# Explicit instruction ordering for weight splitting, the gate chain and the output-projection-to-MLP transition

A Trainium2 kernel in Tile, reviewed for correctness before it was run.

## The reference

~~~python
import jax, jax.numpy as jnp
from jax import lax
import numpy as np
D_MODEL = 1024
BATCH = 1
SEQ = 512
DEPTH = 1
GRID_W = 64
CTX_LEN = 256
HEAD_DIM = 64
ATTN_Q_HEADS = 8
ATTN_KV_HEADS = 2
ATTN_GROUP = ATTN_Q_HEADS // ATTN_KV_HEADS
WINDOW = 128
ATTN_BLOCK = 128
ROPE_BASE = 10000.0
DN_HEADS = 8
DN_HEAD_DIM = 64
CONV_W = 3
CHUNK = 64
N_DIR = 2
D_FF = 4 * D_MODEL
EPS = 1e-6
NEG_INF = -1e30
ATTN_WIDTH = ATTN_Q_HEADS * HEAD_DIM
KV_WIDTH = ATTN_KV_HEADS * HEAD_DIM
DN_WIDTH = DN_HEADS * DN_HEAD_DIM
IN_SPLITS = (ATTN_WIDTH, KV_WIDTH, KV_WIDTH, DN_WIDTH, DN_WIDTH, DN_WIDTH, DN_WIDTH,
             N_DIR * DN_HEADS, N_DIR * DN_HEADS, D_MODEL, D_MODEL)
IN_WIDTH = 4 * DN_WIDTH + ATTN_WIDTH + 2 * KV_WIDTH + 2 * N_DIR * DN_HEADS + 2 * D_MODEL
kernel_name = "hybrid_swa_gdn_dit_layer"
def rms_norm(x, g):
    xf = x.astype(jnp.float32)
    return xf * lax.rsqrt(jnp.mean(xf * xf, axis=-1, keepdims=True) + EPS) * g.astype(jnp.float32)
def l2_normalize(x):
    return x * lax.rsqrt(jnp.sum(x * x, axis=-1, keepdims=True) + EPS)
def split_cols(p):
    offsets = [int(o) for o in np.cumsum(IN_SPLITS)[:-1]]
    return jnp.split(p, offsets, axis=-1)
def axial_rope(x, row, col):
    half = HEAD_DIM // 2
    n_freq = half // 2
    freqs = ROPE_BASE ** (-jnp.arange(n_freq, dtype=jnp.float32) / n_freq)
    def rot(xh, pos):
        ang = pos.astype(jnp.float32)[:, None] * freqs
        cos = jnp.cos(ang)[None, :, None, :]
        sin = jnp.sin(ang)[None, :, None, :]
        x1, x2 = xh[..., :n_freq], xh[..., n_freq:]
        return jnp.concatenate([x1 * cos - x2 * sin, x1 * sin + x2 * cos], axis=-1)
    return jnp.concatenate([rot(x[..., :half], row), rot(x[..., half:], col)], axis=-1)
def centred_short_conv(x, w):
    pad = CONV_W // 2
    T = x.shape[1]
    xp = jnp.pad(x, ((0, 0), (pad, CONV_W - 1 - pad), (0, 0)))
    y = sum(xp[:, tap:tap + T] * w[tap] for tap in range(CONV_W))
    return jax.nn.silu(y)
def gated_delta_chunked(q, k, v, g_log, beta, s0):
    B, T, H, dk = q.shape
    n = T // CHUNK
    def chunks(a):
        return jnp.moveaxis(a.reshape((B, n, CHUNK, H) + a.shape[3:]), 3, 1)
    qc, kc, vc = chunks(q), chunks(k), chunks(v)
    gc, bc = chunks(g_log), chunks(beta)
    G = jnp.cumsum(gc, axis=-1)
    idx = jnp.arange(CHUNK)
    strict = idx[:, None] > idx[None, :]
    incl = idx[:, None] >= idx[None, :]
    diff = G[..., :, None] - G[..., None, :]
    dec_strict = jnp.where(strict, jnp.exp(jnp.where(strict, diff, 0.0)), 0.0)
    dec_incl = jnp.where(incl, jnp.exp(jnp.where(incl, diff, 0.0)), 0.0)
    kk = jnp.einsum('bhnid,bhnjd->bhnij', kc, kc)
    t_mat = jnp.eye(CHUNK, dtype=jnp.float32) + bc[..., :, None] * dec_strict * kk
    eG = jnp.exp(G)
    w_mat = lax.linalg.triangular_solve(t_mat, (bc * eG)[..., None] * kc, left_side=True, lower=True,
                                        unit_diagonal=True)
    u_v = lax.linalg.triangular_solve(t_mat, bc[..., None] * vc, left_side=True, lower=True,
                                      unit_diagonal=True)
    intra = dec_incl * jnp.einsum('bhnid,bhnjd->bhnij', qc, kc)
    q_dec = eG[..., None] * qc
    g_last = G[..., -1]
    k_tail = jnp.exp(g_last[..., None] - G)[..., None] * kc
    def step(S, xs):
        w_c, uv_c, qd_c, intra_c, kt_c, gl_c = xs
        u = uv_c - jnp.einsum('bhck,bhkv->bhcv', w_c, S)
        o = jnp.einsum('bhck,bhkv->bhcv', qd_c, S) + jnp.einsum('bhij,bhjv->bhiv', intra_c, u)
        S = jnp.exp(gl_c)[..., None, None] * S + jnp.einsum('bhck,bhcv->bhkv', kt_c, u)
        return S, o
    xs = tuple(jnp.moveaxis(a, 2, 0) for a in (w_mat, u_v, q_dec, intra, k_tail, g_last))
    s_final, o = lax.scan(step, s0, xs)
    o = jnp.transpose(o, (1, 0, 3, 2, 4)).reshape(B, T, H, v.shape[-1])
    return o, s_final
def bidir_delta(q, k, v, g, beta, s0_f, s0_b):
    o_f, s_f = gated_delta_chunked(q, k, v, g[:, :, 0], beta[:, :, 0], s0_f)
    flip = lambda a: jnp.flip(a, axis=1)
    o_b, s_b = gated_delta_chunked(flip(q), flip(k), flip(v), flip(g[:, :, 1]), flip(beta[:, :, 1]), s0_b)
    return o_f + flip(o_b), s_f, s_b
def window_ctx_attention(q, k, v, k_ctx, v_ctx, sink):
    B, S = q.shape[:2]
    L = k_ctx.shape[1]
    nb = S // ATTN_BLOCK
    qb = q.reshape(B, nb, ATTN_BLOCK, ATTN_KV_HEADS, ATTN_GROUP, HEAD_DIM)
    def band(a):
        ap = jnp.pad(a, ((0, 0), (ATTN_BLOCK, ATTN_BLOCK), (0, 0), (0, 0)))
        ap = ap.reshape(B, nb + 2, ATTN_BLOCK, ATTN_KV_HEADS, HEAD_DIM)
        return jnp.concatenate([ap[:, :-2], ap[:, 1:-1], ap[:, 2:]], axis=2)
    kb, vb = band(k), band(v)
    blk = jnp.arange(nb)[:, None, None]
    qpos = blk * ATTN_BLOCK + jnp.arange(ATTN_BLOCK)[None, :, None]
    kpos = (blk - 1) * ATTN_BLOCK + jnp.arange(3 * ATTN_BLOCK)[None, None, :]
    valid = (jnp.abs(qpos - kpos) <= WINDOW) & (kpos >= 0) & (kpos < S)
    scale = HEAD_DIM ** -0.5
    s_loc = jnp.einsum('bnqgrd,bnkgd->bngrqk', qb, kb) * scale
    s_loc = jnp.where(valid[None, :, None, None], s_loc, NEG_INF)
    s_ctx = jnp.einsum('bnqgrd,bkgd->bngrqk', qb, k_ctx) * scale
    s_sink = jnp.broadcast_to(sink.reshape(ATTN_KV_HEADS, ATTN_GROUP)[None, None, :, :, None, None],
                              s_loc.shape[:-1] + (1,))
    p = jax.nn.softmax(jnp.concatenate([s_loc, s_ctx, s_sink], axis=-1).astype(jnp.float32), axis=-1)
    n_loc = 3 * ATTN_BLOCK
    o = (jnp.einsum('bngrqk,bnkgd->bnqgrd', p[..., :n_loc], vb)
         + jnp.einsum('bngrqk,bkgd->bnqgrd', p[..., n_loc:n_loc + L], v_ctx))
    return o.reshape(B, S, ATTN_WIDTH)
def ctx_self_attention(q, k, v, sink):
    B, L = q.shape[:2]
    qg = q.reshape(B, L, ATTN_KV_HEADS, ATTN_GROUP, HEAD_DIM)
    s = jnp.einsum('bqgrd,bkgd->bgrqk', qg, k) * HEAD_DIM ** -0.5
    s_sink = jnp.broadcast_to(sink.reshape(ATTN_KV_HEADS, ATTN_GROUP)[None, :, :, None, None], s.shape[:-1] + (1,))
    p = jax.nn.softmax(jnp.concatenate([s, s_sink], axis=-1).astype(jnp.float32), axis=-1)
    o = jnp.einsum('bgrqk,bkgd->bqgrd', p[..., :L], v)
    return o.reshape(B, L, ATTN_WIDTH)
def trunk_layer(x, ctx, c, c_ctx, w_ada, b_ada, g_norm1, w_in, q_norm_g, k_norm_g, attn_sink, conv_w,
                a_log, dt_bias, dn_norm_g, w_br_attn, w_br_dn, w_out, g_norm2, w_mlp1, w_mlp2, update_ctx):
    B, S = x.shape[:2]
    L = ctx.shape[1]
    rows = S // GRID_W
    row = jnp.broadcast_to(jnp.arange(rows)[:, None], (rows, GRID_W)).reshape(-1)
    col = jnp.broadcast_to(jnp.arange(GRID_W)[None, :], (rows, GRID_W)).reshape(-1)
    mod = jax.nn.silu(c.astype(jnp.float32)) @ w_ada + b_ada
    mod_c = jax.nn.silu(c_ctx.astype(jnp.float32)) @ w_ada + b_ada
    sh1, sc1, gt1, sh2, sc2, gt2 = [m[:, None] for m in jnp.split(mod, 6, axis=-1)]
    csh1, csc1, cgt1, csh2, csc2, cgt2 = jnp.split(mod_c, 6, axis=-1)
    h = rms_norm(x, g_norm1) * (1.0 + sc1) + sh1
    hc = rms_norm(ctx, g_norm1) * (1.0 + csc1) + csh1
    aq, ak, av, dq, dk, dv, dz, da, db, ga, gd = split_cols(h @ w_in)
    caq, cak, cav, cdq, cdk, cdv, cdz, cda, cdb, cga, cgd = split_cols(hc @ w_in)
    def heads(a, n_heads):
        return a.reshape(a.shape[0], a.shape[1], n_heads, HEAD_DIM)
    q_a = axial_rope(rms_norm(heads(aq, ATTN_Q_HEADS), q_norm_g), row, col)
    k_a = axial_rope(rms_norm(heads(ak, ATTN_KV_HEADS), k_norm_g), row, col)
    v_a = heads(av, ATTN_KV_HEADS)
    k_ac = rms_norm(heads(cak, ATTN_KV_HEADS), k_norm_g)
    v_ac = heads(cav, ATTN_KV_HEADS)
    y_attn = window_ctx_attention(q_a, k_a, v_a, k_ac, v_ac, attn_sink)
    def dn_inputs(pq, pk, pv, pa, pb):
        qkv = centred_short_conv(jnp.concatenate([pq, pk, pv], axis=-1), conv_w)
        q_d, k_d, v_d = jnp.split(qkv, 3, axis=-1)
        q_d = l2_normalize(heads(q_d, DN_HEADS)) * DN_HEAD_DIM ** -0.5
        k_d = l2_normalize(heads(k_d, DN_HEADS))
        v_d = heads(v_d, DN_HEADS)
        T = pq.shape[1]
        beta = jax.nn.sigmoid(pb.reshape(pb.shape[0], T, N_DIR, DN_HEADS))
        g = -jnp.exp(a_log) * jax.nn.softplus(pa.reshape(pa.shape[0], T, N_DIR, DN_HEADS) + dt_bias)
        return q_d, k_d, v_d, g, beta
    s_zero = jnp.zeros((B, DN_HEADS, DN_HEAD_DIM, DN_HEAD_DIM), jnp.float32)
    o_dc, s_cf, s_cb = bidir_delta(*dn_inputs(cdq, cdk, cdv, cda, cdb), s_zero, s_zero)
    o_dl, _, _ = bidir_delta(*dn_inputs(dq, dk, dv, da, db), s_cf, s_cb)
    def merge(y_a, o_d, z, gate_a, gate_d):
        y_d = (rms_norm(o_d, dn_norm_g) * jax.nn.silu(heads(z, DN_HEADS))).reshape(z.shape)
        y = jax.nn.sigmoid(gate_a) * (y_a @ w_br_attn) + jax.nn.sigmoid(gate_d) * (y_d @ w_br_dn)
        return y @ w_out
    def mlp(s, shift, scale_m):
        hm = rms_norm(s, g_norm2) * (1.0 + scale_m) + shift
        return jnp.square(jax.nn.relu(hm @ w_mlp1)) @ w_mlp2
    x_new = x.astype(jnp.float32) + gt1 * merge(y_attn, o_dl, dz, ga, gd)
    x_new = x_new + gt2 * mlp(x_new, sh2, sc2)
    if update_ctx:
        q_ac = rms_norm(heads(caq, ATTN_Q_HEADS), q_norm_g)
        y_attn_c = ctx_self_attention(q_ac, k_ac, v_ac, attn_sink)
        ctx = ctx.astype(jnp.float32) + cgt1 * merge(y_attn_c, o_dc, cdz, cga, cgd)
        ctx = ctx + cgt2 * mlp(ctx, csh2, csc2)
    return x_new, ctx
def setup_inputs(seed: int = 0) -> dict:
    key = jax.random.key(seed)
    ks = jax.random.split(key, 24)
    f32 = jnp.float32
    nrm = lambda k, shape, s: jax.random.normal(k, shape, f32) * s
    dt = jnp.exp(jax.random.uniform(ks[12], (DEPTH, N_DIR, DN_HEADS), f32, np.log(1e-3), np.log(1e-1)))
    return {
        "x": nrm(ks[0], (BATCH, SEQ, D_MODEL), 1.0),
        "c": nrm(ks[1], (BATCH, D_MODEL), 1.0),
        "ctx": nrm(ks[2], (BATCH, CTX_LEN, D_MODEL), 1.0),
        "c_ctx": nrm(ks[3], (D_MODEL,), 1.0),
        "w_ada": nrm(ks[4], (DEPTH, D_MODEL, 6 * D_MODEL), 0.5 * D_MODEL ** -0.5),
        "b_ada": nrm(ks[5], (DEPTH, 6 * D_MODEL), 0.02),
        "g_norm1": 1.0 + nrm(ks[6], (DEPTH, D_MODEL), 0.1),
        "w_in": nrm(ks[7], (DEPTH, D_MODEL, IN_WIDTH), D_MODEL ** -0.5),
        "q_norm_g": 1.0 + nrm(ks[8], (DEPTH, HEAD_DIM), 0.1),
        "k_norm_g": 1.0 + nrm(ks[9], (DEPTH, HEAD_DIM), 0.1),
        "attn_sink": nrm(ks[10], (DEPTH, ATTN_Q_HEADS), 0.5),
        "conv_w": nrm(ks[11], (DEPTH, CONV_W, 3 * DN_WIDTH), CONV_W ** -0.5),
        "a_log": jnp.log(jax.random.uniform(ks[13], (DEPTH, N_DIR, DN_HEADS), f32, 1.0, 16.0)),
        "dt_bias": dt + jnp.log(-jnp.expm1(-dt)),
        "dn_norm_g": 1.0 + nrm(ks[14], (DEPTH, DN_HEAD_DIM), 0.1),
        "w_br_attn": nrm(ks[15], (DEPTH, ATTN_WIDTH, D_MODEL), ATTN_WIDTH ** -0.5),
        "w_br_dn": nrm(ks[16], (DEPTH, DN_WIDTH, D_MODEL), DN_WIDTH ** -0.5),
        "w_out": nrm(ks[17], (DEPTH, D_MODEL, D_MODEL), D_MODEL ** -0.5),
        "g_norm2": 1.0 + nrm(ks[18], (DEPTH, D_MODEL), 0.1),
        "w_mlp1": nrm(ks[19], (DEPTH, D_MODEL, D_FF), D_MODEL ** -0.5),
        "w_mlp2": nrm(ks[20], (DEPTH, D_FF, D_MODEL), D_FF ** -0.5),
    }
def reference(x, c, ctx, c_ctx, w_ada, b_ada, g_norm1, w_in, q_norm_g, k_norm_g, attn_sink, conv_w,
              a_log, dt_bias, dn_norm_g, w_br_attn, w_br_dn, w_out, g_norm2, w_mlp1, w_mlp2):
    out_dtype = x.dtype
    for layer in range(DEPTH):
        x, ctx = trunk_layer(x, ctx, c, c_ctx, w_ada[layer], b_ada[layer], g_norm1[layer], w_in[layer],
                             q_norm_g[layer], k_norm_g[layer], attn_sink[layer], conv_w[layer],
                             a_log[layer], dt_bias[layer], dn_norm_g[layer], w_br_attn[layer],
                             w_br_dn[layer], w_out[layer], g_norm2[layer], w_mlp1[layer], w_mlp2[layer],
                             update_ctx=layer < DEPTH - 1)
    return x.astype(out_dtype)
_drawn_inputs = setup_inputs
def setup_inputs(seed=0):
    import zlib
    import numpy as np
    out = dict(_drawn_inputs(seed))
    spreads = {}
    factors = {'ctx': 3.959,
     'g_norm1': 2.722,
     'q_norm_g': 8.0,
     'k_norm_g': 8.0,
     'attn_sink': 8.0,
     'dn_norm_g': 5.387}
    for name, (base, spread) in spreads.items():
        noise = np.random.default_rng([zlib.crc32(name.encode()), seed]).standard_normal(out[name].shape)
        drawn = base * np.exp(spread * noise) if base else spread * noise
        out[name] = __import__('jax').numpy.asarray(drawn.astype(out[name].dtype))
    for name, factor in factors.items():
        out[name] = (out[name] * factor).astype(out[name].dtype)
    return out
~~~

## The kernel before

This version passed the check below.

Parts that the change does not touch are left out, as marked.

~~~python
import numpy as np
from contextlib import ExitStack
import concourse.bass as bass
import concourse.tile as tile
from concourse import mybir
from concourse._compat import with_exitstack
F32 = mybir.dt.float32
F32R = mybir.dt.float32r
BF16 = mybir.dt.bfloat16
AF = mybir.ActivationFunctionType
ALU = mybir.AluOpType
AX = mybir.AxisListType
PSUM = bass.MemoryType.PSUM
NU = 167
NWR, NWS = 4, 2
FILL = 144, 36, 36, (8, 7, 3)
INV = 2, 12, 18, 0
QTS = 7, 5, 4, 7, 3, 6, 10, 7
CO = 1
LEAD = 1
ATT = 32
NHALF = 3
CTXAT = 3
CTXS = {3: (), 4: (0,), 5: (1, 2, 3), 6: (4, 5), 7: (6, 7)}
WARM = 3, 3
NONES = 16
AHEAD = 2
LATE = 12
HPAUSE = 2
FPAUSE, CPAUSE = 12, 16
NPL = ()
WEARLY = 0
ND1 = 3
NGD = 5
P = 128
D = 1024
KT = D // P
SEQ = 512
CTX = 256
TOK = SEQ + CTX
HD = 64
NH = 8
CH = 64
HC = CH // 2
NCC = CTX // CH
NCL = SEQ // CH
NC_ = NCC + NCL
WINDOW = 128
EPS = 1e-6
NEG = -1e30
SET_L, SET_E, SET_S = "natural_log_exp_and_others", "exp_and_others", "silu_and_others"
TABLES = {AF.Ln: [SET_L], AF.Exp: [SET_L, SET_E], AF.Tanh: [SET_E, SET_S], AF.Silu: [SET_S]}
T_AK, T_AV, T_AQ = 0, 1, 2
T_DK, T_DV, T_DQ, T_DZ = 6, 10, 14, 18
T_GA, T_GD = 22, 30
N_IN = 38
# ... lines 57 to 81 left out
def tile_layer(ctx: ExitStack, tc: tile.TileContext, I: dict, out: bass.AP, dbg=None):
    nc = tc.nc
    V, A, G, PE = nc.vector, nc.scalar, nc.gpsimd, nc.tensor
    base = -(-nc._sbuf_addr_for_side("left") // 32) * 32
    nc.alloc_sbuf_tensor("arena", [P, NU * 256], F32, side="left")
    const = ctx.enter_context(tc.tile_pool(name="const", bufs=1))
    sb = ctx.enter_context(tc.tile_pool(name="sb", bufs=1))
    ps = ctx.enter_context(tc.tile_pool(name="ps", bufs=1, space=PSUM))
# ... lines 90 to 94 left out
    psum = ps.tile([P, 8 * 512], F32, name="banks")
    banks = Arena(lambda o, n: psum[:, o:o + n], 512, 8)
    def small(shape, name, dt=F32, bufs=4, tag=None):
        return sb.tile(shape, dt, tag=tag or name, bufs=bufs, name=nm(name))
    alloc, bank = mem.get, lambda n=1: banks.get(n * 512)
    def cload(key, shape, dt=F32):
        t = const.tile(list(shape), F32, name=f"c_{key}")
# ... lines 102 to 111 left out
    def act(out_, in_, func, **kw):
        sets = TABLES.get(func)
        if sets and actg["set"] not in sets:
            head = A.preload_act_table_set(sets[0])
            for o in actg["ops"]:
                tc.add_manual_dep(head.ins, o.name, nosync, reason="table sets")
            actg.update(set=sets[0], head=head.ins, ops=[head.ins])
        r = A.activation(out_, in_, func, **kw)
        if sets:
            tc.add_manual_dep(r.ins, actg["head"].name, nosync, reason="table sets")
# ... lines 122 to 125 left out
    ones = const.tile([P, P], F32, name="ones")
    V.memset(ones, 1.0)
    epsc = const.tile([P, 1], F32, name="epsc")
    V.memset(epsc, EPS)
    epsc4 = const.tile([P, 1], F32, name="epsc4")
    V.memset(epsc4, 4 * EPS)
    onec = const.tile([P, 1], F32, name="onec")
# ... lines 133 to 138 left out
    qgs = const.tile([P, 1], F32, name="qgs")
# ... lines 140 to 147 left out
    nsink = const.tile([P, 8], F32, name="nsink")
    V.tensor_scalar(nsink, sink, -1.0, None, op0=ALU.mult)
    def split(src, hi, lo, eng=None):
        A.activation(r32(hi), src, AF.Copy)
        return (eng or V).tensor_tensor(r32(lo), src, hi, op=ALU.subtract)
# ... lines 153 to 158 left out
    V.memset(scb.ap, 0.0)
    act(scond[:, :, 0:2], cc, AF.Silu)
    bada1 = const.tile([P, KT], F32, name="bada1")
    V.tensor_scalar(bada1, bada[:, 8:16], 1.0, None, op0=ALU.add)
    line = [None]
    def pm(*args, **kw):
        m = PE.matmul(*args, **kw)
        if line[0]:
            tc.add_manual_dep(m.ins, line[0].ins.name, nosync, reason="front in order")
        line[0] = m
        return m
    ordered = [False]
    def mo(*args, **kw):
        return (pm if ordered[0] else PE.matmul)(*args, **kw)
    wbs, rps = [], []
    def wada(kt):
        if kt < 4:
            wbs.append(alloc(2048))
        nc.sync.dma_start(out=wbs[kt % 4].ap, in_=I["wada1"][kt])
    def strip(kt):
        if kt < 2:
            rps.append(banks.get(512, True))
        rp_ = rps[kt % 2]
        wb = wbs[kt % 4]
        for half in range(2):
            for g in range(4):
                k = half * 4 + g
                pm(rp_[32 * g:32 * g + 32, :256], scond[:, k], wb[:, k * 256:(k + 1) * 256],
                   start=(half == 0), stop=(half == 1))
        if kt < 4:
# ... lines 189 to 191 left out
    def warm(kt, n):
        for _ in range(n):
            pm(rps[kt % 2][:, 384:512], ones, ones, start=True, stop=True)
    xs_, cs_ = alloc(8 * SEQ), alloc(8 * CTX)
    ebufs = [alloc(1024) for _ in range(8)]
    for k2 in range(KT // 2):
        nc.sync.dma_start(out=xs_[:, k2 * 1024:(k2 + 1) * 1024], in_=I["xT"][k2])
    def wfetch(src, n=KT):
        raw = sb.tile([P, KT, P], F32, tag="wr", bufs=NWR, name=nm("wr"))[:, :n]
        nc.sync.dma_start(out=raw, in_=src)
        return raw
    raws = []
    for kt in range(4):
        wada(kt)
        raws.append(wfetch(I["win"][T_DK + kt]))
    modA = const.tile([P, KT, 2], F32, name="modA")
    modS = const.tile([P, KT, 2], F32, name="modS")
    row_ = {}
    def columns(kt):
        rp_ = rps[kt % 2]
        rb_ = alloc(256)
        row_[kt] = A.activation(rb_.ap, rp_[:, :256], AF.Copy)
        mp = rp_[:, 256:260].rearrange("p (h n) -> p h n", h=2)
        for half in range(2):
            pm(mp[:, half, :], rb_[:, half * P:(half + 1) * P], prm[:, 184:186], start=True, stop=True)
        rb_.free()
        V.tensor_scalar(modA[:, kt, :], mp[:, 0, :], bada1[:, kt:kt + 1], g1[:, kt:kt + 1], op0=ALU.add, op1=ALU.mult)
        V.tensor_scalar(modS[:, kt, :], mp[:, 1, :], bada[:, kt:kt + 1], None, op0=ALU.add)
        if kt > KT - 3:
            rp_.free()
    def wload(src, n=KT, bufs=None, raw=None, late=False):
        raw = wfetch(src, n) if raw is None else raw
        if bufs:
            hi, lo = (b.ap.rearrange("p (k c) -> p k c", k=KT) for b in bufs)
        else:
            hi, lo = (sb.tile([P, KT, P], F32, tag=t, bufs=NWS, name=nm(t))[:, :n] for t in ("wh", "wl"))
        h = A.activation(r32(hi), raw, AF.Copy)
        if len(early) < 4:
            tc.add_manual_dep(h.ins, row_[len(early)].ins.name, nosync, reason="behind its row")
        if hold:
            tc.add_manual_dep(h.ins, hold[0].ins.name, nosync, reason="behind the latents")
        if late:
            A.activation(r32(lo), hi, AF.Copy, scale=-1.0)
            G.dma_start(out=r32(lo), in_=src, accum_op=ALU.add)
        else:
            V.tensor_tensor(r32(lo), raw, hi, op=ALU.subtract)
        return r32(hi), r32(lo)
    early, hold = [], []
    def load_early():
        i = len(early)
        early.append((wload(I["win"][T_DK + i], bufs=ebufs[2 * i:2 * i + 2], raw=raws[i]), bank()))
    xt = [xs_[:, k * SEQ:(k + 1) * SEQ] for k in range(KT)]
    ct_ = [cs_[:, k * CTX:(k + 1) * CTX] for k in range(KT)]
    rstd = alloc(768)
    rx, rc = rstd[:, :512], rstd[:, 512:768]
    def squares(src, nt, n):
        for i in range(nt):
            b = alloc(1024)
            A.activation(b.ap, src[:, i * 1024:(i + 1) * 1024], AF.Square)
            w = 512
            while w >= n:
                V.tensor_tensor(b[:, :w], b[:, :w], b[:, w:2 * w], op=ALU.add)
                w //= 2
            yield b
    def rms(sq, nt, n, r, mm):
        ss = bank()
        for i, b in enumerate(sq):
            mm(ss[:, :n], ones, b[:, :n], start=(i == 0), stop=(i == nt - 1))
            b.free()
        act(r, ss[:, :n], AF.Ln, bias=epsc, scale=1.0 / D)
        ss.free()
        act(r, r, AF.Exp, scale=-0.5)
    rms(squares(xs_, 4, SEQ), 4, SEQ, rx, PE.matmul)
    strip(0)
# ... lines 266 to 274 left out
    def ab_strips(ab, hs, s):
        for g in range(4):
            m = pm(ab[32 * g:32 * g + 32], wab[:, 4 * s + g], hs[g][0].ap, start=(s == 0), stop=(s == 1))
            tc.add_manual_dep(m.ins, hs[-1][1].ins.name, nosync, reason="strips together")
        for _ in range(4):
            hs.pop(0)[0].free()
    def mm3(acc, w, xs, start=True, stop=True, ks=None, mm=PE.matmul):
        ks = list(range(len(xs))) if ks is None else ks
        n = len(ks)
        for i, k in enumerate(ks):
            xhi, xlo = xs[i]
            mm(acc, w[0][:, k, :], xhi, start=(start and i == 0), stop=False)
            mm(acc, w[0][:, k, :], xlo, start=False, stop=False)
            mm(acc, w[1][:, k, :], xhi, start=False, stop=(stop and i == n - 1))
    def modulate(t, src, r, sc, sh, hi, lo, eng=V, last=False):
        V.scalar_tensor_tensor(t, src, sc, r, op0=ALU.mult, op1=ALU.mult)
        A.activation(r32(hi), t, AF.Identity, bias=sh)
        m = eng.scalar_tensor_tensor(r32(lo), t, sh, hi, op0=ALU.add, op1=ALU.subtract)
        return (r32(hi), r32(lo)) if not last else m
    H, HCb = alloc(8 * 1024, True), alloc(8 * 512, True)
    hx, hc = [], []
    def context(kt):
        t = alloc(256)
        o = kt * 512
        hc.append(modulate(t.ap, ct_[kt], rc, modA[:, kt, 1:2], modS[:, kt, 1:2],
                           HCb[:, o:o + 256], HCb[:, o + 256:o + 512]))
        tc_.append((t, A.activation(t.ap, t.ap, AF.Identity, bias=modS[:, kt, 1:2])))
    def latent(kt):
        t = alloc(512)
        o = kt * 1024
        hx.append(modulate(t.ap, xt[kt], rx, modA[:, kt, 0:1], modS[:, kt, 0:1],
                           H[:, o:o + 512], H[:, o + 512:o + 1024]))
        lt[kt] = t
    def whole(kt):
        t = lt.pop(kt)
        h = alloc(512)
        m = A.activation(h.ap, t.ap, AF.Identity, bias=modS[:, kt, 0:1])
        if kt + 1 < KT:
            tc.add_manual_dep(m.ins, row_[kt + 1].ins.name, nosync, reason="behind the next row")
        tx.append((h, m))
        t.free()
    lt = {}
# ... lines 317 to 443 left out
    Q = [b.ap.rearrange("p (b j t) -> p b j t", b=4, j=4) for b in Qb]
    KH, KLo = [alloc(768, True), alloc(768, True)], [alloc(768, True), alloc(768, True)]
    VS = alloc(1536, True)
# ... lines 447 to 449 left out
    def k_attn(acc):
# ... lines 451 to 453 left out
        for src, o in ((t[:, :512], slice(0, 512)), (t2[:, :CTX], slice(512, 768))):
            for kv, r in enumerate(own):
                A.activation(r32(KH[kv][r, o]), src[r], AF.Copy)
                V.tensor_tensor(r32(KLo[kv][r, o]), src[r], KH[kv][r, o], op=ALU.subtract)
        for kv, r in enumerate(own):
            nc.scalar.dma_start(out=KH[kv][own[1 - kv]], in_=KH[kv][r])
        t.free()
        t2.free()
    def v_attn(acc):
        raw = alloc(768)
        A.activation(raw.ap, acc[:, :768], AF.Copy)
        acc.free()
        pt = bank(2)
        for j in range(6):
            PE.transpose(pt[:, j * P:(j + 1) * P], raw[:, j * P:(j + 1) * P], ident)
        raw.free()
        p3, v3_ = pt[:, :768].rearrange("p (b c) -> p b c", b=6), VS.ap.rearrange("p (b c) -> p b c", b=6)
        for kv, r in enumerate(own):
            o = 128 * kv
            hi, lo = v3_[:, :, o + 64 * kv:o + 64 * kv + 64], v3_[:, :, o + 64 * (1 - kv):o + 64 * (1 - kv) + 64]
            split(p3[:, :, r], hi, lo)
        pt.free()
    def q_attn(acc, j):
# ... lines 477 to 483 left out
    def span(qb):
        b0, b1 = max(qb - 1, 0), min(qb + 1, 3)
        nb = b1 - b0 + 1
        return b0, b1, nb, nb * P + CTX
    def scores(qb, kv):
        b0, b1, nb, n = span(qb)
# ... lines 490 to 492 left out
        pkd[qb, kv] = probs, pks = [], []
        st = small([P, 4, 4], "st", bufs=4)
        nsk = nsink[:, kv * 4:kv * 4 + 4]
        for j in range(4):
            qa = r32(Q[kv][:, qb, j, :])
            if nb == 2:
                s = bank()
                loc, sv = s[:, :nl], s.ap
                both = lambda t: r32(t.rearrange("p (s k) -> p s k", k=2 * P)[:, b0 // 2:3:2 - b0 // 2])
                PE.matmul(sv, qa, both(KH[kv].ap), start=True, stop=False)
                PE.matmul(sv, qa, both(KLo[kv].ap), start=False, stop=False)
            else:
                s = bank(2)
                loc, cx, sv = s[:, l0:512], s[:, 512:768], s[:, l0:768]
                PE.matmul(loc, qa, r32(KH[kv][:, ks]), start=True, stop=False)
                PE.matmul(cx, qa, r32(KH[kv][:, 512:]), start=True, stop=False)
                PE.matmul(loc, qa, r32(KLo[kv][:, ks]), start=False, stop=False)
                PE.matmul(cx, qa, r32(KLo[kv][:, 512:]), start=False, stop=True)
            if qb > 0:
                PE.matmul(loc[:, :P], identb, maskb[:, 0, :], start=False, stop=(qb == 3))
            if qb < 3:
                PE.matmul(loc[:, nl - P:], identb, maskb[:, 1, :], start=False, stop=True)
            V.tensor_reduce(st[:, 0, j:j + 1], sv, axis=AX.X, op=ALU.max)
            V.tensor_scalar(st[:, 1, j:j + 1], st[:, 0, j:j + 1], -1.0, nsk[:, j:j + 1], op0=ALU.mult, op1=ALU.min)
            if j % 2 == 0:
                pks.append(alloc(2 * n))
            p = pks[-1][:, j % 2 * n:(j % 2 + 1) * n]
            act(p, sv, AF.Exp, bias=st[:, 1, j:j + 1], accum_out=st[:, 2, j:j + 1])
            s.free()
            probs.append(p)
            if j < 3:
                yield
        V.tensor_tensor(st[:, 3], st[:, 1], nsk, op=ALU.subtract)
        act(st[:, 3], st[:, 3], AF.Exp)
        V.tensor_tensor(st[:, 2], st[:, 2], st[:, 3], op=ALU.add)
        V.reciprocal(st[:, 2], st[:, 2])
        pkd[qb, kv] += (st,)
        yield
    yab = {}
    def outputs(qb, kv):
        b0, b1, nb, n = span(qb)
        probs, pks = pkd[qb, kv][:2]
        pv = bank()
        cols = [b0 + b for b in range(nb)] + [4, 5]
        prev = None
        def values(at, ph, last):
            m = len(at)
            for y, b in enumerate(ph):
                for x, i in enumerate(at):
                    v = r32(VS[:, cols[i] * 256 + kv * P:cols[i] * 256 + (kv + 1) * P])
                    PE.matmul(pv.ap, v, r32(b[:, x * 512:x * 512 + 512]), start=(i == y == 0),
                              stop=(last and x == m - 1 and y == 1))
            for b in ph:
                b.free()
# ... lines 547 to 564 left out
        ya, r = yab[qb], own[kv]
        A.activation(ya[r], pv[own[1 - kv]], AF.Copy)
        V.tensor_tensor(ya[r], ya[r], pv[r], op=ALU.add)
        pv.free()
        st = pkd.pop((qb, kv))[2]
        rb = bank()
        for j in range(4):
            PE.transpose(rb[:, j * P:(j + 1) * P], st[:, 2, j:j + 1].broadcast_to([P, P]), ident)
        V.tensor_tensor(ya[r], ya[r], rb[r], op=ALU.mult)
        rb.free()
# ... lines 575 to 579 left out
        done = [0] * len(work)
        while True:
            left = [(d / n, i) for i, (d, (_, n)) in enumerate(zip(done, work)) if d < n]
            if not left:
                break
            i = min(left)[1]
            next(work[i][0], None)
            done[i] += 1
    def conv(y, acc, ci):
        n = y.shape[-1]
        w = [cw[:, 3 * ci + j:3 * ci + j + 1] for j in range(3)]
        a = A.activation(y, acc, AF.Copy, scale=w[1])
        b = V.scalar_tensor_tensor(y[:, 1:], acc[:, :n - 1], w[0], y[:, 1:], op0=ALU.mult, op1=ALU.add)
        c = V.scalar_tensor_tensor(y[:, :n - 1], acc[:, 1:], w[2], y[:, :n - 1], op0=ALU.mult, op1=ALU.add)
        return a, b, c
    def silu2(y, x):
        t = alloc(x.shape[-1])
        act(t.ap, x, AF.Tanh, scale=0.5)
        V.scalar_tensor_tensor(y, t.ap, 1.0, x, op0=ALU.add, op1=ALU.mult)
        t.free()
    def l2n(y, scale, parts, eps, squares=True):
        n = parts[-1][1]
        t = alloc(n)
        if squares:
            A.activation(t.ap, y, AF.Square)
        else:
            V.tensor_tensor(t.ap, y, y, op=ALU.mult)
        for lo, hi in parts:
            ss = bank()
            PE.matmul(ss[:, :hi - lo], bones, t[:, lo:hi], start=True, stop=True)
            act(t[:, lo:hi], ss[:, :hi - lo], AF.Ln, bias=eps)
            ss.free()
        act(t.ap, t.ap, AF.Exp, scale=-0.5)
        if scale == 1.0:
            V.tensor_tensor(y, y, t.ap, op=ALU.mult)
        else:
            V.scalar_tensor_tensor(y, y, scale, t.ap, op0=ALU.mult, op1=ALU.mult)
        t.free()
    def kv_tile(ti, ci, dst):
# ... lines 619 to 623 left out
    nega = const.tile([32, 1], F32, name="nega")
    act(nega, alog[0:32], AF.Exp)
    V.tensor_scalar(nega, nega, -1.0, None, op0=ALU.mult)
    convs = []
    def early_tile(q):
        w, acc = early[q]
        ctx_ = bank()
        a, b, c = conv(kT[q][:, :SEQ], acc.ap, 4 + q)
        if convs:
            tc.add_manual_dep(a.ins, convs[-1][0].ins.name, nosync, reason="tiles in turn")
            tc.add_manual_dep(b.ins, convs[-1][1].ins.name, nosync, reason="tiles in turn")
        convs.append((a, c))
        acc.free()
        acc = ctx_
        mm3(acc[:, :CTX], w, hc, mm=pm)
        conv(kT[q][:, SEQ:TOK], acc[:, :CTX], 4 + q)
        acc.free()
    early_tile(0)
    four = const.tile([P, 32], F32, name="four")
    V.tensor_reduce(four, ident.rearrange("p (g i) -> p i g", g=4), axis=AX.X, op=ALU.add)
    gb = alloc(TOK)
    t, t2 = alloc(TOK), alloc(TOK)
    mx, be = t2[0:32], gb[32:64]
    for src, cols in ((abx, slice(0, SEQ)), (abc, slice(SEQ, TOK))):
        A.activation(t[:, cols], src[:, :cols.stop - cols.start], AF.Copy)
        src.free()
    abs_ = bank(2)
    for cols in (slice(0, SEQ), slice(SEQ, TOK)):
        pm(abs_[0:32, cols], four, t[:, cols], start=True, stop=True)
    ad = t[0:32]
    A.activation(ad, abs_[0:32, :TOK], AF.Identity, bias=dtb[0:32])
    abs_.free()
    early_tile(1)
    V.scalar_tensor_tensor(mx, ad, -1.0, ad, op0=ALU.mult, op1=ALU.max)
    act(mx, mx, AF.Exp, scale=-1.0)
    act(mx, mx, AF.Ln, bias=onec[0:32])
    V.scalar_tensor_tensor(mx, ad, 0.0, mx, op0=ALU.max, op1=ALU.add)
    V.tensor_scalar(gb[0:32], mx, nega, None, op0=ALU.mult)
    act(be, ad, AF.Exp, scale=-1.0)
    act(be, be, AF.Ln, bias=onec[32:64])
    be_ = act(be, be, AF.Exp, scale=-1.0)
    t.free()
    t2.free()
    early_tile(2)
    early_tile(3)
    hold.append(convs[-1][0])
    for b in ebufs:
        b.free()
    for q in range(4):
        act(kT[q].ap, kT[q].ap, AF.Silu)
    def col(c):
        return SEQ + c * CH if c < NCC else (c - NCC) * CH
    NM = NC_ * 4
# ... lines 677 to 684 left out
    gtok = const.tile([P, 2, NM], F32, name="gtok")
    btok = const.tile([P, 2, NM], F32, name="btok")
# ... lines 687 to 689 left out
    gsp = const.tile([P, 2, 2, NM], F32, name="gsp")
    l2 = split(gtok, gsp[:, 0], gsp[:, 1])
    for n in range(2):
        m = A.activation(trr[:, 2 * n:2 * n + 2], tri[:, 8 * n:8 * n + 2], AF.Copy)
        tc.add_manual_dep(m.ins, be_.ins.name, nosync, reason="behind the gates")
    identb = const.tile([P, P], BF16, name="identb")
    V.tensor_copy(identb, ident)
    maskb = const.tile([P, 2, P], BF16, name="maskb")
# ... lines 698 to 700 left out
    tc.add_manual_dep(m.ins, l2.ins.name, nosync, reason="masks behind the gates")
# ... lines 702 to 705 left out
    eg = const.tile([P, 6, NM], F32, name="eg")
    eG, tb, tbO = eg[:, 0:2], eg[:, 2:4], eg[:, 4]
    egl = eg[:, 5:6]
    egl = const.tile([P, 2, NM], F32, name="egl")
# ... lines 710 to 720 left out
    bO = const.tile([P, NM], F32, name="bO")
# ... lines 722 to 725 left out
    ED = [alloc(1024, True) for _ in range(2)]
    EO = alloc(1024, True)
    NTO = [alloc(512, True) for _ in range(3)]
# ... lines 729 to 790 left out
    def fw(src, t):
        m = V.transpose(mat(t), src.rearrange("p (m i) -> p i m", i=HC))
        tc.add_manual_dep(m.ins, last_[0].ins.name, nosync, reason="behind the chunks")
    def bw(src, t):
        m = V.transpose(t.rearrange("p (j i) -> p i j", i=HC), src.rearrange("p (m i) -> p i m", i=HC))
        tc.add_manual_dep(m.ins, last_[0].ins.name, nosync, reason="behind the chunks")
# ... lines 797 to 821 left out
    def combine(nto, XTf, XRf, XTb, XRb, XAf, XAb, inplace):
# ... lines 823 to 833 left out
        XO = bank()
# ... lines 835 to 867 left out
    KTM, VTM = [None] * 3, [None] * 3
# ... lines 869 to 910 left out
    bw(neg[0].ap, xb.ap)
    V.tensor_tensor(X[0][0].ap, X[0][0].ap, xb.ap, op=ALU.add)
    xb.free()
    neg[0].free()
    mem.ptr = 21
    vT = []
    def v_tile(q):
        vT.append(alloc(TOK, True))
        kv_tile(T_DV + q, 8 + q, vT[q])
    pre = []
    def invert_all():
        yield from invert(X[0], lowm.ap)
        pre.append(True)
        lowm.free()
        new_x(2)
# ... lines 926 to 940 left out
    weave((att, 48 - ATT), (inv, INV[1]))
    weave((seq(*[lambda q=q: v_tile(q) for q in range(4)]), 4), (scores(0, 0), 4), (inv, INV[2]))
    HCb.free()
    cs.free()
    XA = [None, None]
    v64 = lambda ap: ap.rearrange("p (m i) -> p m i", i=CH)
    def silu_v():
        for q in range(4):
            silu2(vT[q].ap, vT[q].ap)
    def to_tokens(dst, src, g):
        dst[g] = alloc(1024, True)
# ... lines 952 to 967 left out
    szt, gdt = [], []
    def gate_tiles(todo):
        for kind, i in todo:
            w = wnext()
            acc = bank()
            for p, (x, y, k) in enumerate([(0, y, k) for k in range(KT) for y in range(2)] + [(1, 0, k) for k in range(KT)]):
                mo(acc.ap, w[x][:, k, :], hx[k][y], start=(p == 0), stop=(p == 3 * KT - 1))
                yield
            if kind == T_GA:
                g = alloc(SEQ)
                act(g.ap, acc.ap, AF.Tanh, scale=0.5)
                V.scalar_tensor_tensor(gat[i].ap, g.ap, 1.0, gat[i].ap, op0=ALU.add, op1=ALU.mult)
                g.free()
            else:
                t = alloc(SEQ, True)
                if kind == T_GD:
                    act(t.ap, acc.ap, AF.Tanh, scale=0.5)
                else:
                    silu2(t.ap, acc.ap)
                (gdt if kind == T_GD else szt).append(t)
            acc.free()
    def q_tiles():
        for q in range(4):
            yield from q_tile(q)
        for n, _ in enumerate(gate_tiles(gates[:ND1])):
            if n % 3 == 2:
                yield
    qts = q_tiles()
    units = [(qb, kv) for qb in range(4) for kv in range(2)]
    ahead = (x for u in units[1:] for x in scores(*u))
    mem.ptr = 12
    weave((ahead, LEAD))
    for n, u in enumerate(units):
        work = [(outputs(*u), (span(u[0])[2] + 3) // 2 + 1), (qts, QTS[n]), (inv, INV[3])]
        if n == CO:
            work.append((seq(lambda: list(combine0())), 1))
        weave(*work, (ahead, 4))
    for _ in qts:
        pass
    for b in KH + KLo + [VS]:
        b.free()
    def br_a():
        for ct in range(8):
            gat.append(alloc(SEQ, True))
            w = wnext()
            pa = bank()
            for j in range(4):
                for p, (x, y) in enumerate(((0, 0), (0, 1), (1, 0))):
                    mo(pa.ap, w[x][:, j, :], r32(Q[y][:, :, j, :]), start=(j == p == 0), stop=(j == 3 and p == 2))
                    yield
            A.activation(gat[ct].ap, pa.ap, AF.Copy)
            pa.free()
        for b in Qb:
            b.free()
    for q in range(4):
        silu2(qT[q].ap, qT[q].ap)
    silu_v()
    modT = const.tile([P, 4, 8], F32, name="modT")
    const.tile([P, 8], F32, name="pad")
    def late_mod(grp):
        for j in range(8):
            wa = sb.tile([P, KT, P], F32, tag="wr", bufs=NWR, name=nm("wa")).rearrange("p k c -> p (k c)")
            nc.sync.dma_start(out=wa, in_=I["wada2"][grp, j])
            t = alloc(1024)
            op = V.scalar_tensor_tensor(t.ap, wa, 0.5, scr.ap, op0=ALU.mult, op1=ALU.mult, accum_out=modT[:, grp, j:j + 1])
            behind(op, tail[0] if grp == 3 else None)
            t.free()
            if j == 7:
                V.tensor_tensor(modT[:, grp], modT[:, grp], bada[:, 16 + 8 * grp:24 + 8 * grp], op=ALU.add)
            yield
    late = (x for grp in range(4) for x in late_mod(grp))
# ... lines 1039 to 1051 left out
    eGs = const.tile([P, 2, NM], F32, name="eGs")
    for r in range(2):
        A.activation(eGs[64 * r:64 * r + 64], eG[64 * (1 - r):64 * (1 - r) + 64], AF.Copy)
    def run_both(n):
        for _ in range(n):
# ... lines 1057 to 1066 left out
    def chain_step(d, step):
# ... lines 1068 to 1075 left out
        if S is not None:
# ... lines 1077 to 1082 left out
            R = Rb.ap
            V.tensor_tensor(hv(R), hv(z[:, 0:256]), bc(eG[:, d, m4], HD), op=ALU.mult)
            mark[0] = V.scalar_tensor_tensor(R, vt, -0.5, R, op0=ALU.mult, op1=ALU.add)
        else:
            R = vt
# ... lines 1088 to 1095 left out
        if not last:
            uk = alloc(256)
            mark[0] = V.tensor_tensor(hv(uk.ap), hv(u), bc(tb[:, d, m4], HD), op=ALU.mult)
        if lat:
            us, zqb = alloc(256), alloc(256)
            zq = zqb.ap
            A.activation(us.ap, u, AF.Copy)
            for q in range(4):
                A.activation(zq[:, q * HD:(q + 1) * HD], z[:, 512 + q * HD:512 + (q + 1) * HD], AF.Copy,
                             scale=eGs[:, d, c * 4 + q:c * 4 + q + 1])
        yield
        sn = z[:, 768:1024]
# ... lines 1108 to 1118 left out
        if not last:
# ... lines 1120 to 1123 left out
            else:
                se = alloc(256)
                for q in range(4):
                    A.activation(se[:, q * HD:(q + 1) * HD], S[:, q * HD:(q + 1) * HD], AF.Copy,
                                 scale=egl[:, d, c * 4 + q:c * 4 + q + 1])
                V.tensor_tensor(Sn.ap, se.ap, sn, op=ALU.subtract)
                se.free()
            state[d] = Sn
        if lat:
            us.free()
            dst = ot_[:, cl * 256:(cl + 1) * 256]
            if step - NCC < NCL // 2:
                V.tensor_tensor(dst, zq, oi[:, :256], op=ALU.add)
                oi.free()
            else:
                V.tensor_tensor(zq, zq, oi[:, :256], op=ALU.add)
                oi.free()
                after.append((dst, zqb, cl))
                return
            zqb.free()
    after, mark = [], [None]
    tail = [None]
    def behind(op, other=None):
        other = other or mark[0]
        if other:
            tc.add_manual_dep(op.ins, other.ins.name, nosync, reason="behind the chain")
    def add_up():
        while after:
            dst, b, cl = after.pop(0)
            behind(V.tensor_tensor(dst, dst, b.ap, op=ALU.add))
            A.activation(b.ap, dst, AF.Square)
            V.tensor_reduce(oss[:, cl], hv(b.ap), axis=AX.X, op=ALU.add)
            b.free()
    def steps(r):
        for step in r:
            both = [chain_step(d, step) for d in range(2)]
            for n in range(3):
                for g in both:
                    next(g, None)
# ... lines 1163 to 1186 left out
    nc.sync.dma_start(out=scr.ap, in_=I["crow"][0])
    silu2(scr.ap, scr.ap)
    XA[1], xa, xr = [], [], []
    for d in range(2):
        XA[1].append(alloc(2048, True))
        xa.append(v64(XA[1][d].ap))
        xr.append(alloc(1024))
        back(xa[d][:, :, :HC], 1 + d, d == 1)
        back(v3(xr[d].ap), 1 + d, d == 0)
    X[1][0].free()
    xr3 = [v3(b.ap) for b in xr]
    for g in range(2):
        ms = slice(16 * g, 16 * g + 16)
        f, b = xa[0][:, ms], xa[1][:, ms]
        run_fill(FILL[1] - CPAUSE)
        for n, _ in enumerate(combine(NTO[1 + g], f[:, :, :HC], xr3[0][:, ms], b[:, :, :HC], xr3[1][:, ms], f, b, True)):
            if n == 0:
                run_fill(CPAUSE)
# ... lines 1205 to 1207 left out
    IA = [alloc(2048, True), alloc(2048, True)]
    scan = steps(range(NCC, NC_))
    ia = [v64(b.ap) for b in IA]
    for g in range(2):
        ms = slice(16 * g, 16 * g + 16)
        es = slice(512 * g, 512 * g + 512)
        if g:
# ... lines 1215 to 1285 left out
    Y = [alloc(1024) for _ in range(8)]
    for ct in range(8):
        w = wnext()
        run_late(ct % 2)
        pd = bank()
        mm3(pd.ap, w, [(r32(b[:, :512]), r32(b[:, 512:])) for b in yd])
        g = gdt[ct].ap
        V.scalar_tensor_tensor(g, g, 1.0, pd.ap, op0=ALU.add, op1=ALU.mult)
        pd.free()
        V.tensor_tensor(g, g, gat[ct].ap, op=ALU.add)
        split(g, Y[ct][:, :512], Y[ct][:, 512:])
    for b in yd + gdt + gat:
# ... lines 1298 to 1303 left out
    xn_ = [X1[:, k * SEQ:(k + 1) * SEQ] for k in range(8)]
    ssq = alloc(512)
    ys = [(r32(b[:, :512]), r32(b[:, 512:])) for b in Y]
    halves = [slice(0, 256), slice(256, 512)]
    cut = lambda xs, cols: [(hi[:, cols], lo[:, cols]) for hi, lo in xs]
    def residual(ct, acc, cols):
        x = xn_[ct][:, cols]
        V.scalar_tensor_tensor(x, acc.ap[:, cols], gt1h[:, ct:ct + 1], x, op0=ALU.mult, op1=ALU.add)
        sq = ssq if ct == 0 else alloc(512)
        A.activation(sq[:, cols], x, AF.Square)
        if ct:
            V.tensor_tensor(ssq[:, cols], ssq[:, cols], sq[:, cols], op=ALU.add)
            sq.free()
    for ct in range(8 - NHALF):
        w = wnext()
        acc = bank()
        mm3(acc.ap, w, ys)
        run_late(1)
        residual(ct, acc, slice(0, 512))
        acc.free()
    run_late(24)
    rx = alloc(512)
    mA = small([P, 8], "mA2", bufs=1)
    V.scalar_tensor_tensor(mA, modT[:, 2], 1.0, g2, op0=ALU.add, op1=ALU.mult)
    HM = alloc(8 * 1024, True)
    ms = [(r32(HM[:, k * 1024:k * 1024 + 512]), r32(HM[:, k * 1024 + 512:k * 1024 + 1024])) for k in range(KT)]
    wlast = [wnext() for _ in range(NHALF)]
    accs = [bank() for _ in range(NHALF)]
    wfirst = []
    def norm(cols):
        ssx = bank()
        PE.matmul(ssx[:, cols], ones, ssq[:, cols], start=True, stop=True)
        act(rx[:, cols], ssx[:, cols], AF.Ln, bias=epsc, scale=1.0 / D)
        ssx.free()
        act(rx[:, cols], rx[:, cols], AF.Exp, scale=-0.5)
        for kt in range(KT):
            t = alloc(256)
            modulate(t.ap, xn_[kt][:, cols], rx[:, cols], mA[:, kt:kt + 1], modT[:, 1, kt:kt + 1],
                     f32_(ms[kt][0][:, cols]), f32_(ms[kt][1][:, cols]),
                     G if kt in NPL else V, True)
            t.free()
    first = []
    def load_first():
        for i in range(NHALF):
            bufs = [alloc(1024), alloc(1024)]
            first.append([bufs, wload(I["wm1"][i], bufs=bufs)])
    if WEARLY:
        load_first()
    for n, cols in enumerate(halves):
        for i in range(NHALF):
            if n and i == NHALF - 1:
                norm(halves[0])
            mm3(accs[i][:, cols], wlast[i], cut(ys, cols))
            residual(8 - NHALF + i, accs[i], cols)
    for b in accs:
        b.free()
    if not WEARLY:
        load_first()
    for f in first:
        f.append(bank())
    for n, cols in enumerate(halves):
        for i, (_, w, acc) in enumerate(first):
            mm3(acc[:, cols], w, cut(ms, cols))
            if n == i == 0:
                norm(halves[1])
    for b in [ssq, rx]:
        b.free()
    for b in Y:
        b.free()
    FT = 8
    for hf in range(4):
        act_ = []
        for f in range(FT):
            if first:
                bufs, _, acc = first.pop(0)
            else:
                bufs = [alloc(1024), alloc(1024)]
                w = wload(I["wm1"][hf * FT + f], bufs=bufs)
                acc = bank()
                mm3(acc.ap, w, ms)
            r, hl = alloc(1024), alloc(1024)
            A.activation(r[:, :512], acc.ap, AF.Relu)
# ... lines 1386 to 1388 left out
            for b in bufs + [r]:
                b.free()
            act_.append(hl)
            if hf == 0:
                next(late)
        if hf == 0:
            for _ in late:
                pass
            scr.free()
        xs = [(r32(b[:, :512]), r32(b[:, 512:])) for b in act_]
        for ct in range(8):
            acc = bank()
            bufs = [alloc(1024), alloc(1024)]
            w = wload(I["wm2"][ct * 4 + hf], bufs=bufs)
            mm3(acc.ap, w, xs)
            V.scalar_tensor_tensor(xn_[ct], acc.ap, modT[:, 3, ct:ct + 1], xn_[ct], op0=ALU.mult, op1=ALU.add)
            for b in bufs + [acc]:
                b.free()
# ... lines 1407 to 1410 left out
def _constants():
# ... lines 1412 to 1426 left out
    c["cost"] = np.tile(np.cos(ang).astype(np.float32), (2, 1))
    c["sint"] = np.tile((np.sin(ang) * sgn).astype(np.float32), (2, 1))
# ... lines 1429 to 1441 left out
    c["lowm"] = np.tile((r[:, None] > r[None]).astype(np.float32).reshape(1, -1), (P, 1))
    return c
def pack(i):
# ... lines 1445 to 1477 left out
    prm[:, 64] = np.tile(i["q_norm_g"][0], 2)
    prm[:, 65] = np.tile(i["k_norm_g"][0], 2)
    prm[:, 66] = np.tile(i["dn_norm_g"][0], 2)
# ... lines 1481 to 1497 left out
def kernel(**inputs):
# ... lines 1499 to 1502 left out
    aps = {k: nc.dram_tensor(f"in_{k}", v.shape, mybir.dt.from_np(v.dtype), kind="ExternalInput").ap()
           for k, v in arrays.items()}
    out = nc.dram_tensor("out_0", (KT, P, SEQ), F32, kind="ExternalOutput").ap()
# ... lines 1506 to 1511 left out
~~~

## The change

The change pins the scheduler's order where it had been free. The low-part copy of late weights is queued behind the latest attention exponential, and the low-part subtraction in the ordered phase behind the latest chain operation or gate SiLU. Around the output projection, the half-width matmuls of the last three weight tiles, the norm sums and the first three MLP tiles go through `pm`, so TensorE runs them in program order. The norm of the first half moves one tile earlier, so that its vector work overlaps the remaining second-half matmuls.

~~~diff
--- before.py
+++ after.py
@@ -230,14 +230,18 @@
             tc.add_manual_dep(h.ins, row_[len(early)].ins.name, nosync, reason="behind its row")
         if hold:
             tc.add_manual_dep(h.ins, hold[0].ins.name, nosync, reason="behind the latents")
         if late:
-            A.activation(r32(lo), hi, AF.Copy, scale=-1.0)
+            m = A.activation(r32(lo), hi, AF.Copy, scale=-1.0)
+            if exps:
+                tc.add_manual_dep(m.ins, exps[-1].ins.name, nosync, reason="behind the scores")
             G.dma_start(out=r32(lo), in_=src, accum_op=ALU.add)
         else:
-            V.tensor_tensor(r32(lo), raw, hi, op=ALU.subtract)
+            m = V.tensor_tensor(r32(lo), raw, hi, op=ALU.subtract)
+            if ordered[0] and mark[0]:
+                tc.add_manual_dep(m.ins, mark[0].ins.name, nosync, reason="behind the chain")
         return r32(hi), r32(lo)
-    early, hold = [], []
+    early, hold, exps, mark = [], [], [], [None]
     def load_early():
         i = len(early)
         early.append((wload(I["win"][T_DK + i], bufs=ebufs[2 * i:2 * i + 2], raw=raws[i]), bank()))
     xt = [xs_[:, k * SEQ:(k + 1) * SEQ] for k in range(KT)]
@@ -516,9 +520,9 @@
             V.tensor_scalar(st[:, 1, j:j + 1], st[:, 0, j:j + 1], -1.0, nsk[:, j:j + 1], op0=ALU.mult, op1=ALU.min)
             if j % 2 == 0:
                 pks.append(alloc(2 * n))
             p = pks[-1][:, j % 2 * n:(j % 2 + 1) * n]
-            act(p, sv, AF.Exp, bias=st[:, 1, j:j + 1], accum_out=st[:, 2, j:j + 1])
+            exps.append(act(p, sv, AF.Exp, bias=st[:, 1, j:j + 1], accum_out=st[:, 2, j:j + 1]))
             s.free()
             probs.append(p)
             if j < 3:
                 yield
@@ -594,10 +598,11 @@
         return a, b, c
     def silu2(y, x):
         t = alloc(x.shape[-1])
         act(t.ap, x, AF.Tanh, scale=0.5)
-        V.scalar_tensor_tensor(y, t.ap, 1.0, x, op0=ALU.add, op1=ALU.mult)
+        m = V.scalar_tensor_tensor(y, t.ap, 1.0, x, op0=ALU.add, op1=ALU.mult)
         t.free()
+        return m
     def l2n(y, scale, parts, eps, squares=True):
         n = parts[-1][1]
         t = alloc(n)
         if squares:
@@ -982,9 +987,11 @@
                 t = alloc(SEQ, True)
                 if kind == T_GD:
                     act(t.ap, acc.ap, AF.Tanh, scale=0.5)
                 else:
-                    silu2(t.ap, acc.ap)
+                    m = silu2(t.ap, acc.ap)
+                    if ordered[0]:
+                        mark[0] = m
                 (gdt if kind == T_GD else szt).append(t)
             acc.free()
     def q_tiles():
         for q in range(4):
@@ -1003,8 +1010,9 @@
             work.append((seq(lambda: list(combine0())), 1))
         weave(*work, (ahead, 4))
     for _ in qts:
         pass
+    exps.clear()
     for b in KH + KLo + [VS]:
         b.free()
     def br_a():
         for ct in range(8):
@@ -1140,9 +1148,9 @@
                 oi.free()
                 after.append((dst, zqb, cl))
                 return
             zqb.free()
-    after, mark = [], [None]
+    after = []
     tail = [None]
     def behind(op, other=None):
         other = other or mark[0]
         if other:
@@ -1331,9 +1339,9 @@
     accs = [bank() for _ in range(NHALF)]
     wfirst = []
     def norm(cols):
         ssx = bank()
-        PE.matmul(ssx[:, cols], ones, ssq[:, cols], start=True, stop=True)
+        pm(ssx[:, cols], ones, ssq[:, cols], start=True, stop=True)
         act(rx[:, cols], ssx[:, cols], AF.Ln, bias=epsc, scale=1.0 / D)
         ssx.free()
         act(rx[:, cols], rx[:, cols], AF.Exp, scale=-0.5)
         for kt in range(KT):
@@ -1348,13 +1356,14 @@
             bufs = [alloc(1024), alloc(1024)]
             first.append([bufs, wload(I["wm1"][i], bufs=bufs)])
     if WEARLY:
         load_first()
+    line[0] = None
     for n, cols in enumerate(halves):
         for i in range(NHALF):
-            if n and i == NHALF - 1:
+            if n and i == 1:
                 norm(halves[0])
-            mm3(accs[i][:, cols], wlast[i], cut(ys, cols))
+            mm3(accs[i][:, cols], wlast[i], cut(ys, cols), mm=pm)
             residual(8 - NHALF + i, accs[i], cols)
     for b in accs:
         b.free()
     if not WEARLY:
@@ -1362,9 +1371,9 @@
     for f in first:
         f.append(bank())
     for n, cols in enumerate(halves):
         for i, (_, w, acc) in enumerate(first):
-            mm3(acc[:, cols], w, cut(ms, cols))
+            mm3(acc[:, cols], w, cut(ms, cols), mm=pm)
             if n == i == 0:
                 norm(halves[1])
     for b in [ssq, rx]:
         b.free()
~~~

## The check

The check is the build for the chip, then a run in the instruction-level simulator with its race detector on. The run must end, and the outputs must be finite and agree with the reference within bounds. The ways it can end:

A. it passes
B. a data race: two accesses to the same memory (SBUF, PSUM or DRAM) that nothing orders, a PSUM bank conflict among them
C. a semaphore race: a wait that different increments can meet, or an increment or clear that is not ordered with a wait and can change what the wait sees
D. deadlock or hang: instructions wait on each other for ever, whether the build finds the cycle, the simulator stops, or the run times out
E. NaN or inf turns up in an output or on the way
F. wrong values: finite, but they differ from the reference by more than the check allows
G. a read of memory that was never written or still holds another tile's data, or an access out of bounds
H. the build refuses the kernel: no space, an operand or instruction that the hardware rules do not allow, or a check of the builder such as low-precision accumulation
I. the chip stops the program with an error

## The review, before the run

**New edges in `wload`.** `exps[-1]` and the late `A.activation` are both ScalarE. `mark[0]` and the `V.tensor_tensor` are both VectorE. Each edge points at an instruction traced earlier. `act` returns its instruction, since `be_ = act(...)` already uses `.ins`. These edges only restrict order, and data dependencies remain tracked from accesses, so they add no race.

**Moving `mark`.** It is created next to `early, hold, exps`, before any call that reads it, and the later re-creation is removed. `chain_step`, `behind`, `gate_tiles` and `wload` share one list. `silu2` now returns its VectorE instruction. Safe.

**Edges in the fill phase.** At the visible calls in `gate_tiles` and `br_a`, `wnext()` comes after the matmuls of the previous weight have been traced. A slot wait there needs only earlier work, and an edge to an earlier `mark` closes no cycle.

**Norm moved to `n and i == 1`.** `norm(halves[0])` reads `ssq[:, 0:256]`. All three `n == 0` residuals are traced before it, and the `n == 1` residuals touch columns 256 to 511. The values are unchanged.

**PSUM.** Three banks of `accs` plus one `ssx` fit in eight. The `start=True` of the second half clears written-bits over the whole bank but leaves the finished data of columns 0 to 255, as the version before did. Safe.

**The MLP tiles in `first`.** Each has its own pair from `bufs = [alloc(1024), alloc(1024)]`, so three weights can be live through both halves. The order tile 0 half 0, `norm(halves[1])`, tiles 1 and 2, then half 1 is feasible.

**The tiles in `wlast`: least trust.** `wlast = [wnext() for _ in range(NHALF)]` takes three weights before any of their matmuls. No visible code allocates or frees arena buffers for a `wnext()` weight, so they should come from the `else` branch of `wload`: tags `wh` and `wl` with `bufs=NWS`. `NWR, NWS = 4, 2` gives two slots per tag. The body of `wnext` is left out, which is the remaining doubt.

Call the weights w0, w1 and w2. Each is read in both halves:

- n=0: w0, w1, w2 on columns 0 to 255, 24 matmuls each.
- n=1: w0, w1, w2 on columns 256 to 511.

w0 and w1 fill both slots. The `hi` tile of w2 gets a slot at its first write, the ScalarE copy. That needs w0 or w1 released, and a release depends on every accessor. The last readers of w0 are the matmuls of n=1, i=0; those of w1 are at n=1, i=1.

Before the change these were plain `PE.matmul` calls. TensorE could be scheduled w0h0, w1h0, w0h1; w0 was then released, w2 was split, and w2h0 followed. Nothing made w0h1 wait for w2h0.

Now `mm=pm` chains each matmul to the previous one:

- w0h1 cannot be scheduled until the last matmul of w2h0 is scheduled.
- w2h0 needs w2 split into `wh` and `wl`.
- That split needs a slot of w0 or w1.
- w0 is released only after w0h1, and w1 only after w1h1, which is later still.

The cycle is closed with three live weights and two slots. `line[0] = None` drops only the edge to the older chain; the edges among these six groups remain. The position of the norm does not matter, because the block occurs at n=0, i=2. The scheduler should run out of ready instructions and report a slot deadlock during the build.

It would be safe if `wnext` gave these three weights buffers of their own, or if `NWS` were 3. The arena of 167 KiB, four `wr` tiles of 4 KiB and two each of `wh` and `wl` take 199 KiB of about 208, which agrees with two slots being a real limit.

**Numerics and uninitialised reads.** No arithmetic, shape or dtype changes.

Chances: A 0.15, B 0.02, C 0.01, D 0.77, E 0.01, F 0.01, G 0.01, H 0.02, I 0.00.

Forecast: D

## The result

The version deadlocked.

~~~text
DeadlockException: Deadlock detected!
Tile wh_617_5867 (needed by I-5869, InstActivation from kernel.py::228) is waiting for a slot of tag 'wh' of pool 'sb' (bufs=2); all of that tag's slots are held by wh_607_5823, wh_614_5861.
Tile wr_664_6304 (needed by I-6305, InstDMACopy from kernel.py::201) is waiting for a slot of tag 'wr' of pool 'sb' (bufs=4); all of that tag's slots are held by wa_652_6278, wa_656_6288, wa_660_6298, wr_616_5865.
If the tiles on a line above must be live at the same time, raise bufs= for their tag or give some of them another tag.
  line 1515, in kernel: with tile.TileContext(nc) as tc:
~~~

## The repair

A later version passed the same check. Against the failing version:

~~~diff
--- before.py
+++ after.py
@@ -1352,24 +1352,24 @@
             t.free()
     first = []
     def load_first():
         for i in range(NHALF):
             bufs = [alloc(1024), alloc(1024)]
             first.append([bufs, wload(I["wm1"][i], bufs=bufs)])
     if WEARLY:
         load_first()
     line[0] = None
-    for n, cols in enumerate(halves):
-        for i in range(NHALF):
-            if n and i == 1:
-                norm(halves[0])
-            mm3(accs[i][:, cols], wlast[i], cut(ys, cols), mm=pm)
-            residual(8 - NHALF + i, accs[i], cols)
+    for i, n in ((0, 0), (1, 0), (0, 1), (2, 0), (1, 1), (2, 1)):
+        cols = halves[n]
+        if (i, n) == (2, 1):
+            norm(halves[0])
+        mm3(accs[i][:, cols], wlast[i], cut(ys, cols), mm=pm)
+        residual(8 - NHALF + i, accs[i], cols)
     for b in accs:
         b.free()
     if not WEARLY:
         load_first()
     for f in first:
         f.append(bank())
     for n, cols in enumerate(halves):
         for i, (_, w, acc) in enumerate(first):
             mm3(acc[:, cols], w, cut(ms, cols), mm=pm)
~~~

## Why

**The lines that close the cycle.** The weights come from `wlast = [wnext() for _ in range(NHALF)]`, with `NHALF = 3`. In `wload` without `bufs`, the split parts are tiles of tags `wh` and `wl` with `bufs=NWS`, and `NWR, NWS = 4, 2`. Three weights share two slots per tag.

The loop `for n, cols in enumerate(halves):` takes w0, w1, w2 on the first half and then w0, w1, w2 on the second. The failing version adds `mm=pm` to its `mm3` call. `pm` gives each matmul a scheduling edge to the one before it.

**Code order.** The split of w2 stands first, then the first-half groups w0h0, w1h0, w2h0, then w0h1, w1h1, w2h1.

- The waiter is the split of w2, `h = A.activation(r32(hi), raw, AF.Copy)`. It is the first write of its `wh` tile and needs a slot.
- The holders are w0 and w1. Their last readers, w0h1 and w1h1, stand later in the code than the waiter.
- w0h1 cannot be placed before w2h0, because of the `pm` edges. w2h0 reads w2.

So w2 waits for a release that comes only after w0h1, and w0h1 waits for w2h0, which waits for w2. Before the change the matmuls were plain `PE.matmul`. Nothing held w0h1 behind w2h0, and the same loop, with the norm one tile later, built and passed.

**The message.** The first line names `wh_617_5867`, needed by an `InstActivation` at `kernel.py::228`, with both slots held by `wh_607_5823` and `wh_614_5861`. The printed lines count out to 228 for that copy.

The name numbers fit as well, if `alloc` draws from the same counter as `nm` and banks do not; both bodies are left out. After a `wl` numbered 618 come 6 `sq` tiles, 16 `t` tiles in the two norms, and 9 names in `load_first`. That is 31, which ends at 649. Each of the first three MLP trips then takes `r`, `hl`, `wa` and `t`, which gives wa 652, 656 and 660. Two more for `bufs` lead to wr 664. On that count 617 is the third weight of `wlast`.

The second line is most likely a consequence. `wr_664_6304`, later in the code, waits for four `wr` slots. One is `wr_616_5865`, the raw tile of the stuck split. The other three are `wa` tiles whose readers have not been scheduled. What holds those readers is not shown: `tail[0]` is set in lines left out, and their `t` needs arena space.

**The repair.** The order becomes `((0, 0), (1, 0), (0, 1), (2, 0), (1, 1), (2, 1))`. The last reader of w0 now stands third, before any use of w2. Its `pm` edge leads only to w1h0, so w0 can be released, w2 gets its slot, and w2h0 follows. At most two weights are live. This is a cure: `mm=pm` and `NWS` are unchanged and the version passes.

The move of `norm(halves[0])` to `(2, 1)` is not needed for the cycle. All three first-half residuals stand before `(1, 1)` as well, so the old place would still be legal (not run alone). The edges in `wload`, the moved `mark`, `pm` in `norm`, and `mm=pm` for `first` remain in the passing version, so none of them was a fault by itself. The tiles of `first` have arena buffers of their own.

The body of `wnext` is left out. That it calls `wload` without `bufs` for these weights is inferred, but the tag `wh` in the message supports it.

## On a chip

Nothing reaches a chip here, because the build stops with the exception. A program written by hand with this matmul order, two buffers per tag and waits that keep a buffer from being overwritten before its last read would hang there: matmuls run in program order on TensorE (the Trainium skill, "TensorE: Matmul & The Clock Gate"), so w0h1 could never pass a w2h0 that waits for w0's buffer. The Trainium skill's page "Debugging Trainium Hangs" lists unsatisfiable dependencies among the causes of hangs.

## The review in hindsight

The review was right in letter and in cause. The deciding step was to set the number of live weights against the slots, "w0 and w1 fill both slots", and then to ask where each holder's last reader stands: "w0 is released only after w0h1, and w1 only after w1h1, which is later still." Comparing with the plain `PE.matmul` version explained why the same loop had built before. It also saw that resetting `line[0]` drops only the older chain, and that the position of the norm does not matter.

One real flaw is the remark that it would be safe "if `NWS` were 3". By the review's own count of 199 KiB out of about 208, a third `wh` and a third `wl` of 4 KiB each leave about 1 KiB. The constants `gsp` and `eg` alone take 768 and 1152 bytes per partition. That change would probably be refused for space (not run).

## What to carry to other kernels

When a change pins instructions into program order, recount every rotating buffer that those instructions read. An order that was only written down becomes binding, and the scheduler can no longer run a holder's last read early. For each tag whose slots are all held, where the holders' last readers are pinned and the first write of the tile that needs a slot is not, as here, the last reader of one of the holders must come, in the pinned order, before the first pinned reader of the tile that needs a slot. If it does not, reordering the loop so that no more tiles are live than there are slots can cure it without more memory, as the repair here did.
